# A change to a kernel

A Trainium2 kernel in raw Bass. Each change is traced through the code before it is run; then its result is given, and at the end why.

## The inputs

From the reference program:

~~~python
D_MODEL = 1024
BATCH = 1
SEQ = 256
DEPTH = 1
N_MIXERS = 4
RMS_EPS = 1e-6
N_MOD = 6
SB_HEADS = 16
SB_HEAD_DIM = D_MODEL // SB_HEADS
SB_QBLOCK = 128
GLA_HEADS = 4
GLA_DK = D_MODEL // (2 * GLA_HEADS)
GLA_DV = D_MODEL // GLA_HEADS
GLA_GATE_RANK = 16
GLA_GATE_TAU = 16.0
GLA_CHUNK = 64
GLA_IN = 2 * GLA_HEADS * GLA_DK + 2 * GLA_HEADS * GLA_DV + GLA_GATE_RANK
CONV_WIDTH = 3
DIL_PATTERNS = ((128, 1), (512, 4), (2048, 16))
DIL_GROUPS = len(DIL_PATTERNS)
DIL_HEADS = 8
DIL_HEAD_DIM = 64
DIL_QBLOCK = 128
MOE_GROUPS = 4
MOE_PER_GROUP = 8
MOE_EXPERTS = MOE_GROUPS * MOE_PER_GROUP
MOE_TOPK = 2
MOE_D_FF = D_MODEL // 2
MOE_BLOCK = 128
N_SB = (DEPTH + 3) // N_MIXERS
N_GLA = (DEPTH + 2) // N_MIXERS
N_CONV = (DEPTH + 1) // N_MIXERS
N_DIL = DEPTH // N_MIXERS
CHUNK = 64
M_HEADS = 4
M_HEAD_DIM = D_MODEL // M_HEADS
M_WIDTH = M_HEADS * M_HEAD_DIM
CONV_K = 4
SGU_BLOCK = 128
SGU_GROUPS = 4
SGU_WIDTH = D_MODEL
SGU_GROUP_DIM = SGU_WIDTH // SGU_GROUPS
def setup_inputs(seed=0):
    out = dict(first_inputs(seed))
    for name, value in second_inputs(seed + 1).items():
        if name != "x":
            out[name + "_2"] = value
    return out
def setup_inputs(seed=0):
    import zlib
    import numpy as np
    out = dict(_drawn_inputs(seed))
    spreads = {}
    factors = {'ada_b': 3.695,
     'norm_g': 4.145,
     'moe_b_grp': 8.0,
     'moe_b_exp': 8.0,
     'mlstm_conv_b_2': 8.0,
     'mlstm_b_igate_2': 200.0,
     'mlstm_head_norm_g_2': 4.508,
     'sgu_norm_g_2': 4.004,
     'sgu_norm_b_2': 30.099,
     'ffn2_norm_g_2': 3.111}
    for name, (base, spread) in spreads.items():
        noise = np.random.default_rng([zlib.crc32(name.encode()), seed]).standard_normal(out[name].shape)
        drawn = base * np.exp(spread * noise) if base else spread * noise
        out[name] = __import__('jax').numpy.asarray(drawn.astype(out[name].dtype))
    for name, factor in factors.items():
        out[name] = (out[name] * factor).astype(out[name].dtype)
    return out
~~~

## The kernel

This version passes the check below. Parts that the changes do not touch are left out, as marked.

~~~python
from contextlib import ExitStack
import concourse.bass as bass
from concourse import mybir
FP32 = mybir.dt.float32
INT32 = mybir.dt.int32
F32R = mybir.dt.float32r
ALU = mybir.AluOpType
ACT = mybir.ActivationFunctionType
AX = mybir.AxisListType.X
P = 128
D = 1024
T = 256
NT = T // P
KD = D // P
NB = 512
RMS_EPS = 1e-6
LN_EPS = 1e-5
HEADS, DH = 16, 64
BLK = 3 * P
GROUPS, EXPERTS, FF_E = 4, 32, 512
CAP = 32
EG = P // CAP
NEG = EXPERTS // EG
# ... lines 24 to 27 left out
MH, MD = 4, 256
# ... lines 29 to 36 left out
class BankPlan:
    def __init__(self):
        self.uses, self.emptied, self.filled, self.turn = {}, [0] * 8, [0] * 8, 0
    def use(self, name, bank=None, fills=1):
        if bank is None:
            bank = self.turn % 8
            self.turn += 1
        self.uses[name] = (bank, self.emptied[bank], self.filled[bank])
        self.emptied[bank] += 1
        self.filled[bank] += fills
def plan_banks():
    plan = BankPlan()
    def transposes(j):
        for tt in range(NT):
            for half in range(2):
                plan.use(("T", j, tt, half))
    for j in range(5):
        if j < 4:
            plan.use(("ada", j))
        if j:
            plan.use(("mod", j - 1))
    transposes(0)
    for u in range(4):
        for i in range(2):
            plan.use(("qk", u, i))
    for u in range(2):
        for tt in range(NT):
            plan.use(("v", u, tt))
    for h in range(HEADS + 2 * SKEW):
        if h < HEADS:
# ... lines 67 to 75 stand in the diff
        for tt in range(NT):
# ... lines 77 to 82 stand in the diff
        for j in range(FF // 256):
            plan.use(("gate", n, j), bank=2 * (j % 2))
            plan.use(("up", n, j), bank=2 * (j % 2) + 1)
        for i in range(4):
            plan.use(("down", n, i), bank=4 + i)
    transposes(2)
    plan.use(("cols",))
    ffn(0)
    plan.turn = 0
    transposes(3)
    plan.use(("if",))
    for u in range(4):
        for i in range(2):
            plan.use(("cq", u, i))
        if u == 0:
            plan.use(("B",))
        if u == 2:
            plan.use(("uT",))
        if u == 3:
            plan.use(("Mbc", 0))
            plan.use(("Mbc", 1))
            plan.use(("Mt",))
            plan.use(("ws",))
    for u in range(2):
        for tt in range(NT):
            plan.use(("mv", u, tt))
    for u in range(4):
        for tt in range(NT):
            plan.use(("mz", u, tt))
        plan.use(("s", u))
    for u in range(2):
        for h in (2 * u, 2 * u + 1):
            for tt in range(NT):
                plan.use(("num", h, tt))
        for tt in range(NT):
            plan.use(("mo", u, tt))
    for u in range(2):
        for tt in range(NT):
            plan.use(("mgm", u, tt))
    for tt in range(NT):
        for half in range(2):
            plan.use(("sv", tt, half))
    for u in range(2):
        for tt in range(NT):
            plan.use(("mgs", u, tt))
    transposes(4)
    for u in range(2):
        for tt in range(NT):
            plan.use(("mout", u, tt))
    transposes(5)
    ffn(1)
    return plan.uses
# ... lines 135 to 145 left out
def build_program(nc, x_in, c_in, ada_w, ada_b, norm_g, final_g, sb_w_in, sb_w_out, moe_w_grp, moe_b_grp,
                  moe_w_exp, moe_b_exp, moe_w_gate, moe_w_up, moe_w_down, ffn1_norm_g, ffn1_w_in, ffn1_w_out,
                  mix_norm_g, w_mix_in, conv_w, conv_b, b_igate, b_fgate, head_g, sgu_g, sgu_b, sgu_w_s,
                  sgu_b_s, w_mix_out, ffn2_norm_g, ffn2_w_in, ffn2_w_out, final2_g, out):
    uses = plan_banks()
    ctx = ExitStack()
    with ctx:
        def place(name, offset, shape, dt=FP32):
# ... lines 154 to 156 left out
            assert offset + size <= REST_END, name
            return nc.alloc_sbuf_tensor_at(name, [shape[0], size], dt, offset=BASE + 4 * offset), size
        def sb(name, shape, dt=FP32):
            t, size = place(name, at[0], shape, dt)
            at[0] += -(-size // 8) * 8
            assert at[0] <= REST, (name, at)
            return shaped(t[:], shape[1:])
# ... lines 164 to 169 left out
        def area(name, offset, *sizes, dt=FP32):
            return shaped(place(name, offset, [P, *sizes], dt)[0][:], sizes)
# ... lines 172 to 174 left out
        TAIL, TAIL_END, REST, REST_END = RING_B * SLOT, RING_A * SLOT, 32792, 53192
        at = [TAIL_END]
        x = sb("x", [P, NT, D])
        hn_at = at[0]
        hn = sb("hn", [P, NT, D])
        gain0 = sb("gain0", [P, D])
        gain1 = sb("gain1", [P, D])
        ident = sb("ident", [P, P])
        neg_ge = sb("neg_ge", [P, P])
        neg_ones = sb("neg_ones", [P, P])
        ones = sb("ones", [P, P])
        lt = sb("lt", [P, P])
        le = sb("le", [P, P])
        pick = sb("pick", [MH, MH, P])
        iota = sb("iota", [P, EXPERTS])
        iotam = sb("iotam", [P, EXPERTS])
        ccol = sb("ccol", [P, 2, KD])
        ss = sb("ss", [P, 7, NT])
        eps = sb("eps", [P, 2])
        rs = sb("rs", [P, 7, NT])
        wr = sb("wr", [P, KD, GROUPS + EXPERTS])
        rbias = sb("rbias", [P, GROUPS + EXPERTS])
        gbias = sb("gbias", [P, 2 * MH])
        wif = sb("wif", [P, KD, 2 * MH])
        assert P == 2 * NT * EXPERTS
        strip = sb("strip", [P, P])
        posm, gw = (strip[:, i * NT * EXPERTS:(i + 1) * NT * EXPERTS].rearrange("p (a e) -> p a e", a=NT)
                    for i in range(2))
        maxcount = sb("maxcount", [1, 1], INT32)
        rows84 = sb("rows84", [84, P])
        psum = ctx.enter_context(nc.psum_tensor("psum", [P, 8, NB], FP32))
        ring = area("ring", 0, TAIL_END)
        hT = area("hT", REST, KD, T)
        oT = hT
        modb = area("modb", REST + 2048, 6, D)
        qkT = area("qkT", REST + 8192, 2 * KD, T)
        vtok = area("vtok", REST + 12288, NT, D)
        att_az = area("att_az", REST + 14336, 4, BLK)
        att_sp = area("att_sp", REST + 15872, 4, BLK)
        att_a = area("att_a", REST + 17408, 4, BLK)
        crep = area("crep", REST + 18944, KD, CAP)
        early_at = [REST + 14336, REST + 2048 + 2 * D]
        ewh = [area(f"ewh{i}", early_at[i], HALF, dt=F32R) for i in range(2)]
        ewl = [area(f"el{i}", early_at[i] + HALF, HALF, dt=F32R) for i in range(2)]
        ehTh = area("ehTh", REST, KD, T, dt=F32R)
        ehTl = area("ehTl", hn_at, KD, T, dt=F32R)
        adp = area("adp", REST + 19200, 2, NB)
        m_sel = area("m_sel", REST + 8192, NT, EG, CAP)
        m_wsel = area("m_wsel", REST + 8448, NT, EG, CAP)
        m_xT = area("m_xT", REST + 8704, KD, P)
        m_wT = area("m_wT", REST + 9728, NT, P)
        m_sg = area("m_sg", REST + 9984, FF_E)
        m_h = area("m_h", REST + 10496, FF_E)
        m_hT = area("m_hT", REST + 11008, KF_E, P)
        m_y = area("m_y", REST + 11520, D)
# ... lines 230 to 236 left out
        assert TAIL + 6 * HALF <= TAIL_END
        actTh = area("actTh", REST, NF, T, dt=F32R)
        actTl = area("actTl", REST + 5632, NF, T, dt=F32R)
        sil = area("sil", REST + 11264, 2, NB)
        prod = area("prod", REST + 12288, 2, NB)
        mqkT = area("mqkT", REST, 2 * KD, T)
        sig_o = area("sig_o", REST, NT, D)
        sig_gm = area("sig_gm", REST + 2048, NT, D)
        conv = area("conv", REST + 4096, 2, NB)
        sdec = area("sdec", REST + 4096, 2, BLK)
        vx = area("vx", REST + 5120, NT, MH, MD + 1)
        zu = area("zu", REST + 7176, NT, D)
        wrows = area("wrows", REST + 7176, SG, P)
        zv = area("zv", REST + 9224, NT, D)
        decay = area("decay", REST + 11272, MH, BLK)
        wsT = area("wsT", REST + 12808, SG, P)
        gain_sg = area("gain_sg", REST + 13320, D)
        gain_sb = area("gain_sb", REST + 14344, D)
        wifh = area("wifh", REST + 15368, KD, 2 * MH, dt=F32R)
        wifl = area("wifl", REST + 15432, KD, 2 * MH, dt=F32R)
        small = area("small", REST + 15496, 800)
        mT = small[0:MH, 536:536 + T]
        assert REST + 15496 + 800 <= HOLE
# ... lines 260 to 275 left out
        x_in_s, c_in_s, ada_b_s, rt_s, colrow_s, ws_s, if_s, gsg_s, out_s = (sem(n) for n in (
            "x_landed", "c_landed", "ada_b_landed", "router_landed", "colrows_landed", "ws_landed", "if_landed",
            "gain_sg_landed", "out_stored"))
        gain_in = [sem(f"gain_landed{i}") for i in range(8)]
        part_s = sem("ada_part")
        hTh_s = sem("hT_high")
        ada_b2_s = sem("ada_b_rest_landed")
# ... lines 283 to 292 left out
        dve_s, act_s, pool_s = sem("dve_steps"), sem("act_steps"), sem("pool_steps")
# ... lines 294 to 313 left out
        def await_unit_used(eng, unit):
            kind, u = unit
            if kind == "qkv":
                eng.wait_ge(early_l, 2 * (u + 1))
            else:
                await_full(eng, {"ada": ("ada", u), "out": ("out", u, 1)}[kind])
# ... lines 320 to 328 left out
        def filled(ins, name):
            ins.then_inc(bank_full[uses[name][0]], 1)
        def await_full(eng, name, nth=1):
            b, _, f = uses[name]
            eng.wait_ge(bank_full[b], f + nth)
            return psum[:, b, :]
        def emptied(ins, name):
            ins.then_inc(bank_free[uses[name][0]], 1)
        def await_copied(eng, name):
# ... lines 338 to 344 stand in the diff
                    "gm": 6 * D + 2 * MH, "gs": 7 * D + 2 * MH}
        mix_units = [("q", 0), ("q", 1), ("k", 0), ("k", 1), ("v", 0), ("v", 1), ("z", 2), ("z", 3),
                     ("z", 0), ("z", 1), ("o", 0), ("o", 1), ("gm", 0), ("gm", 1), ("gs", 0), ("gs", 1)]
        n_in, n_out = FF // 256, -(-NF // 4)
        units_b = [("in", 0, j) for j in range(n_in)] + [("down", 0, j) for j in range(n_out)]
# ... lines 350 to 411 left out
        mixin_v = w_mix_in[0].rearrange("(k p) n -> p k n", p=P)
# ... lines 413 to 422 left out
        def _(sp):
            def load_k(slot, view, cols, landed):
                dst = by_k(slot)
                for a in range(2):
                    sp.dma_start(dst[:, 4 * a:4 * a + 4, :], view[:, 4 * a:4 * a + 4, cols:cols + NB])\
                      .then_inc(landed, 16)
            for n, (kind, j) in enumerate(units_a):
                if n >= RING_A:
                    await_unit_used(sp, units_a[n - RING_A])
                view = {"ada": ada_v, "qkv": sbin_v, "out": sbout_v}[kind]
                load_k(slot_a(n), view, j * NB, wa_in[n % RING_A])
            def expert_units(first, g, it, S, landed):
                for u in range(UNITS_PER_GROUP):
                    n = first + u
                    if S is main and isinstance(it, int) and u < RING_A:
                        await_unit_used(sp, units_a[NA - RING_A + u])
# ... lines 439 to 466 left out
            for n, unit in enumerate(units_b):
# ... lines 468 to 486 left out
                elif unit[0] == "mix":
                    load_k(dst, mixin_v, mix_cols[unit[1]] + NB * unit[2], s)
                else:
                    load_k(dst, mixout_v, NB * unit[1], s)
        @block.gpsimd
        def _(pool):
            chain = Chain(pool, pool_s)
            g = nc.gpsimd
            for t, v in ((ident, 0.0), (neg_ge, -1.0), (lt, 1.0), (le, 1.0), (pick, 0.0), (strip, 0.0)):
                last = chain.step(g.memset(t, v))
            g.memset(neg_ones, -1.0).then_inc(consts, 1)
            g.memset(ones, 1.0).then_inc(consts, 1)
# ... lines 499 to 509 left out
            g.affine_select(out=pick, in_=pick, compare_op=ALU.not_equal, fill=1.0, base=0,
                            pattern=[[-1, MH], [0, P]], channel_multiplier=1).then_inc(consts, 1)
            for e in range(EG):
                chain.link(g.affine_select(out=strip, in_=strip, compare_op=ALU.not_equal, fill=1.0, base=-CAP * e,
                                           pattern=[[0, P]], channel_multiplier=1))
            g.iota(iota, pattern=[[1, EXPERTS]], base=0, channel_multiplier=0,
                   allow_small_or_imprecise_dtypes=True).then_inc(consts, 1)
            g.iota(iotam, pattern=[[1, EXPERTS]], base=-64, channel_multiplier=0,
# ... lines 518 to 523 left out
            for h in range(HEADS + SKEW):
                if h < HEADS:
# ... lines 526 to 534 left out
            for h in range(MH):
# ... lines 536 to 539 left out
            pool.wait_ge(gain_in[5], 16)
            for tt in range(NT):
                for u in range(2):
                    await_copied(pool, ("mo", u, tt))
                g.tensor_tensor(out=sig_o[:, tt, :], in0=sig_o[:, tt, :], in1=gain1, op=ALU.mult).then_inc(gg_s, 1)
            for u in range(2):
                sl = slice(NB * u, NB * u + NB)
                for tt in range(NT):
                    pool.wait_ge(gg_s, tt + 1)
                    await_copied(pool, ("mgm", u, tt))
# ... lines 550 to 552 left out
        def _(act):
            a = nc.scalar
            chain = Chain(act, act_s)
            def row(v):
                return v.partition_broadcast(P)
            act.dma_start(ccol[:, 0, :], c_in[0].rearrange("(p k) -> p k", k=KD)).then_inc(c_in_s, 16)
            act.dma_start(x, x_in[0].rearrange("(t p) d -> p t d", p=P)).then_inc(x_in_s, 16)
            modb_row = modb.rearrange("p a d -> p (a d)")[0:1, :]
            act.dma_start(modb_row[:, 0:2 * D], ada_b[0:1, 0:2 * D]).then_inc(ada_b_s, 16)
            act.dma_start(gain0, row(norm_g[0, 0])).then_inc(gain_in[0], 16)
            act.wait_ge(c_in_s, 16)
            a.activation(ccol[:, 1, :], ccol[:, 0, :], ACT.Silu).then_inc(c_silu, 1)
            def squares(i, tiles=range(NT)):
# ... lines 566 to 569 left out
                for tt in tiles:
                    if 1 <= i <= 3:
                        act.wait_ge(x_ready, NT * (i - 1) + tt + 1)
                    elif i:
                        await_copied(act, {4: ("down", 0, 2 * tt + 1), 5: ("mout", 1, tt), 6: ("down", 1, 2 * tt + 1)}[i])
                    a.activation(hn[:, tt, :], x[:, tt, :], ACT.Square, scale=D ** -0.5, accum_out=ss[:, i, tt:tt + 1])\
# ... lines 576 to 581 left out
                act.wait_ge(var_ready, n + 1)
                a.activation(var, var, ACT.Sqrt, bias=eps[:, 1:2]).then_inc(inv_ready, 1)
            def transposed(j):
                for half in range(2):
                    b = await_full(act, ("T", j, 0, half))
                    emptied(a.activation(hT[:, 4 * half:4 * half + 4, 0:P], by_k(b, 4), ACT.Copy),
# ... lines 588 to 605 stand in the diff
                if h >= 2:
                    await_early_used(act, h - 2)
                a.activation(early_half(h, ewh), early_raw(h), ACT.Copy).then_inc(early_h, 1)
            early_high(0)
            early_high(1)
            for tt in range(NT):
                for half in range(2):
                    b = await_full(act, ("T", 0, tt, half))
                    a.activation(ehTh[:, 4 * half:4 * half + 4, P * tt:P * tt + P], by_k(b, 4), ACT.Copy)\
# ... lines 615 to 620 stand in the diff
                emptied(a.activation(qkT[:, 4 * u:4 * u + 2, :], by_k(b, 2), ACT.Copy,
                                     scale=DH ** -0.5 if u < 2 else 1.0), ("qk", u, 0))
                early_high(2 * u + 3)
            early_high(10)
            early_high(11)
            await_early_used(act, 11)
            act.dma_start(modb_row[:, 2 * D:], ada_b[0:1, 2 * D:]).then_inc(ada_b2_s, 16)
            a.preload_act_table_set("natural_log_exp_and_others")
            for h in range(HEADS + SKEW + 1):
                if h < HEADS:
# ... lines 631 to 637 left out
                if h >= SKEW + 1:
                    g = h - SKEW - 1
                    await_copied(act, ("z", g))
# ... lines 641 to 646 left out
            act.dma_start(gain1, row(ffn1_norm_g[0])).then_inc(gain_in[3], 16)
# ... lines 648 to 651 left out
            a.activation(route[:, 64:128], route[:, 64:128], ACT.Exp).then_inc(r_exp, 1)
            def expert_copies(it, S):
                act.wait_ge(S.x_full, it + 1)
                a.activation(m_xT[:, 0:4, :], by_k(psum[:, 0, :], 4), ACT.Copy).then_inc(S.xa, 1)
                await_units(act, S, it, KD)
# ... lines 657 to 662 stand in the diff
            act.wait_ge(r_done, 1)
            longest = act.value_load(maxcount, min_val=0, max_val=T)
            with act.If(longest > CAP):
                with act.Fori(0, ROUNDS - 1) as r:
                    with act.If(longest > (r + 1) * CAP):
# ... lines 668 to 672 left out
            def split_to(limit):
                while given[0] < min(limit, len(halves)):
# ... lines 675 to 683 left out
                    if units_b[n] == ("down", units_b[n][1], n_out - 1):
                        assert NF - 4 * (n_out - 1) == 2
                    a.activation(dst, src, ACT.Copy).then_inc(split_h, 1)
# ... lines 687 to 692 left out
            def high_of_hT():
                for tt in range(NT):
                    for half in range(2):
                        b = await_full(act, ("T", turn[0], tt, half))
                        a.activation(hTh[:, 4 * half:4 * half + 4, P * tt:P * tt + P], by_k(b, 4), ACT.Copy)\
# ... lines 698 to 700 left out
            def ffn(n):
                def silu(j):
# ... lines 703 to 705 left out
                    emptied(a.activation(sil[:, j % 2, :], b, ACT.Silu), ("gate", n, j))
                def high(j):
                    act.wait_ge(prod_s, n * n_in + j + 1)
                    a.activation(actTh[:, 2 * j:2 * j + 2, :], by_k(prod[:, j % 2, :], 2), ACT.Copy)\
# ... lines 710 to 721 left out
            act.dma_start(gain0, row(mix_norm_g[0])).then_inc(gain_in[4], 16)
            high_of_hT()
            b = await_full(act, ("cols",))
            emptied(a.activation(cols, b[:, 0:84], ACT.Copy), ("cols",))
            act.wait_ge(if_s, 48)
            a.activation(wifh, wif, ACT.Copy).then_inc(wif_s, 1)
            act.dma_start(gain1, row(head_g[0])).then_inc(gain_in[5], 16)
# ... lines 729 to 732 left out
            act.dma_start(gain_sg, row(sgu_g[0])).then_inc(gsg_s, 16)
            act.dma_start(gain_sb, row(sgu_b[0])).then_inc(gsg_s, 16)
            act.dma_start(gain0, row(ffn2_norm_g[0])).then_inc(gain_in[6], 16)
# ... lines 736 to 752 left out
            def qk_silu(n):
                await_copied(act, ("cq", n // 2, n % 2))
# ... lines 755 to 763 left out
            def decays():
                for i in range(2):
                    await_copied(act, ("Mbc", i))
                    for h in (2 * i, 2 * i + 1):
                        a.activation(decay[:, h, :], decay[:, h, :], ACT.Exp, scale=-1.0).then_inc(d_s, 1)
                await_copied(act, ("Mt",))
                a.activation(small[:, 160:168], small[:, 160:168], ACT.Exp, scale=-1.0).then_inc(em_s, 1)
            def copies(name, u, dst, func, tiles=(0, 1)):
                for tt in tiles:
                    b = await_full(act, (name, u, tt))
                    emptied(a.activation(dst(tt), b, func), (name, u, tt))
            def part(t, u):
                return lambda tt: t[:, tt, NB * u:NB * u + NB]
            def spatial_weights():
                b = await_full(act, ("ws",))
                emptied(a.activation(wsT, by_k(b, 4), ACT.Copy), ("ws",))
            def v_copy(u):
                b = await_full(act, ("mv", u, 0))
                emptied(a.activation(vx[:, 0, 2 * u:2 * u + 2, 0:MD], by_k(b, 2), ACT.Copy), ("mv", u, 0))
            def heads(u):
                for h in (2 * u, 2 * u + 1):
                    for tt in range(NT):
                        b = await_full(act, ("num", h, tt))
                        a.activation(hm[:, tt, MD * h:MD * h + MD], b[:, 0:MD], ACT.Copy)
                        emptied(a.activation(small[:, 432 + 2 * h + tt:433 + 2 * h + tt], b[:, MD:MD + 1], ACT.Copy),
# ... lines 789 to 808 left out
            act.dma_start(gain1, row(final2_g)).then_inc(gain_in[7], 16)
# ... lines 810 to 820 left out
        def _(dve):
# ... lines 822 to 824 left out
            def norm(i, gain, shift=None, dst=hn, ready=None, tiles=range(NT)):
                for tt in tiles:
                    dve.wait_ge(rs_ready, NT * i + tt + 1)
                    link(v.reciprocal(rs[:, i, tt:tt + 1], rs[:, i, tt:tt + 1]))
                    ins = v.scalar_tensor_tensor(dst[:, tt, :], x[:, tt, :], rs[:, i, tt:tt + 1], gain,
                                                 ALU.mult, ALU.mult)
                    if shift is not None:
                        link(ins)
                        ins = v.tensor_tensor(dst[:, tt, :], dst[:, tt, :], shift, ALU.add)
                    ins.then_inc(hn_ready if ready is None else ready, 1)
            def transposed(j):
                for half in range(2):
                    b = await_full(dve, ("T", j, 1, half))
                    emptied(v.tensor_copy(hT[:, 4 * half:4 * half + 4, P:T], by_k(b, 4)), ("T", j, 1, half))
            dve.wait_ge(c_silu, 1)
            v.tensor_copy(crep, ccol[:, 1, :].unsqueeze(2).to_broadcast([P, KD, CAP])).then_inc(c_rep, 1)
            def ada_part(j):
                b = await_full(dve, ("ada", j))
                if j >= 2:
                    await_full(dve, ("mod", j - 2))
                emptied(v.tensor_copy(adp[:, j % 2, :], b), ("ada", j))
                await_copied(dve, ("ada", j))
                r = adp[0:1, j % 2, :]
                v.tensor_tensor(r, r, modb[0:1, j // 2, NB * (j % 2):NB * (j % 2) + NB], ALU.add).then_inc(part_s, 1)
            def ada_sum(j):
                b = await_full(dve, ("mod", j))
                emptied(v.tensor_copy(modb[:, j // 2, NB * (j % 2):NB * (j % 2) + NB], b), ("mod", j))
            dve.wait_ge(ada_b_s, 16)
            for j in range(5):
                if j < 4:
                    ada_part(j)
                if j:
                    ada_sum(j - 1)
            await_copied(dve, ("mod", 3))
            dve.wait_ge(gain_in[0], 16)
            link(v.scalar_tensor_tensor(modb[:, 1, :], modb[:, 1, :], 1.0, gain0, ALU.add, ALU.mult))
            norm(0, modb[:, 1, :], modb[:, 0, :])
            await_full(dve, ("T", 0, 1, 1))
            for tt in range(NT):
                for half in range(2):
# ... lines 865 to 867 left out
                    emptied(v.tensor_tensor(ehTl[sl], by_k(b, 4), ehTh[sl].bitcast(FP32), ALU.subtract),
# ... lines 869 to 875 left out
            for u in range(4):
                early_rest(2 * u + 2)
                b = await_full(dve, ("qk", u, 1))
                emptied(v.tensor_scalar(qkT[:, 4 * u + 2:4 * u + 4, :], by_k(b, 2),
                                        DH ** -0.5 if u < 2 else 1.0, None, ALU.mult), ("qk", u, 1))
                early_rest(2 * u + 3)
            for u in range(2):
                if u == 0:
                    early_rest(10)
                for tt in range(NT):
                    b = await_full(dve, ("v", u, tt))
                    emptied(v.tensor_copy(vtok[:, tt, NB * u:NB * u + NB], b), ("v", u, tt))
                if u == 0:
                    early_rest(11)
            dve.wait_ge(ada_b2_s, 16)
# ... lines 891 to 897 left out
            for h in range(HEADS + 2 * SKEW + 2):
                if 1 <= h <= HEADS:
                    softplus_head(h - 1)
                if SKEW + 1 <= h <= HEADS + SKEW:
                    g = h - SKEW - 1
                    b = await_full(dve, ("z", g), 2)
# ... lines 904 to 919 stand in the diff
                for tt in range(NT):
                    b = await_full(dve, ("out", u, tt))
                    step = adp[:, tt, :]
                    ins = v.tensor_tensor(step, b, modb[:, 2, NB * u:NB * u + NB], ALU.mult)
                    emptied(ins, ("out", u, tt))
                    await_copied(dve, ("out", u, tt))
                    part = x[:, tt, NB * u:NB * u + NB]
                    ins = v.tensor_tensor(part, part, step, ALU.add)
                    if u == 1:
                        ins.then_inc(x_ready, 1)
                        norm(1, modb[:, 4, :], modb[:, 3, :], tiles=[tt])
# ... lines 931 to 937 left out
            gl_e = rt(0, NT, GROUPS)
            ex = rt(64, NT, EXPERTS)
            logit = rt(128, NT, 36)
            gl, el = logit[:, :, 0:GROUPS], logit[:, :, GROUPS:]
            ohg, t4, negm = rt(208, NT, GROUPS), rt(216, NT, GROUPS), rt(224, NT, GROUPS)
            one_of = rt(240, NT, EXPERTS)
            pm, t32 = rt(304, NT, EXPERTS), rt(368, NT, EXPERTS)
            oh1, oh2, chosen = rt(432, NT, EXPERTS), rt(496, NT, EXPERTS), rt(560, NT, EXPERTS)
# ... lines 946 to 949 left out
            def wide8(s):
                return s.unsqueeze(3).to_broadcast([P, NT, GROUPS, EXPERTS // GROUPS])
            def by_group(s):
                return s.rearrange("p a (g e) -> p a g e", g=GROUPS)
            dve.wait_ge(rt_s, 64)
            b = await_full(dve, ("router", 0))
            ins = v.tensor_tensor(logit, b[:, 0:P].rearrange("p (a n) -> p a n", a=NT)[:, :, 0:36],
                                  rbias.unsqueeze(1).to_broadcast([P, NT, 36]), ALU.add)
            emptied(ins, ("router", 0))
            await_copied(dve, ("router", 0))
# ... lines 960 to 966 left out
            first_max(ohg, gl, gmax, GROUPS, t4)
            v.tensor_tensor(gl_e, gl, wide(gmax, GROUPS), ALU.subtract).then_inc(r_diff, 1)
# ... lines 969 to 972 left out
            v.tensor_tensor(ex, t32, wide(emax, EXPERTS), ALU.subtract).then_inc(r_diff, 1)
# ... lines 974 to 978 left out
            link(v.tensor_tensor(one_of, ex, wide(esum, EXPERTS), ALU.mult))
            link(v.tensor_tensor(by_group(pm), by_group(one_of), wide8(t4), ALU.add))
            first_max(oh1, pm, p1, EXPERTS, t32)
            link(v.scalar_tensor_tensor(pm, oh1, -4.0, pm, ALU.mult, ALU.add))
            first_max(oh2, pm, p2, EXPERTS, t32)
# ... lines 984 to 989 left out
            link(v.tensor_tensor(gw, oh1, wide(p1, EXPERTS), ALU.mult))
            link(v.tensor_tensor(t32, oh2, wide(p2, EXPERTS), ALU.mult))
            link(v.tensor_tensor(gw, gw, t32, ALU.add))
            b = await_full(dve, ("router", 1))
# ... lines 994 to 996 left out
            ins = v.scalar_tensor_tensor(posm, b[:, 0:64].rearrange("p (a n) -> p a n", a=NT), 1.0, chosen,
                                         ALU.add, ALU.mult)
            emptied(ins, ("router", 1))
            await_copied(dve, ("router", 1))
            link(v.tensor_scalar(posm, posm, -1.0, None, ALU.add))
            def expert_steps(g, it, S, steps):
# ... lines 1003 to 1007 left out
                v.tensor_tensor(m_sel, slots, per_slot(posm), ALU.is_equal).then_inc(S.steps, 1)
                dve.wait_ge(S.steps, steps)
                v.tensor_tensor(m_wsel, m_sel, per_slot(gw), ALU.mult).then_inc(S.sel, 1)
# ... lines 1011 to 1016 left out
                for half in range(2):
                    sl = slice(NB * half, NB * half + NB)
                    v.tensor_tensor(m_y[:, sl], psum[:, 6 + half, :], modb[:, 5, sl], ALU.mult).then_inc(S.y, 1)
                dve.wait_ge(S.c_full, it + 1)
                for tt in range(NT):
                    for half in range(2):
                        part = x[:, tt, NB * half:NB * half + NB]
# ... lines 1024 to 1029 stand in the diff
            longest = dve.value_load(maxcount, min_val=0, max_val=T)
            with dve.If(longest > CAP):
                dve.sem_inc(over.acc, 1)
                with dve.Fori(0, ROUNDS - 1) as r:
                    with dve.If(longest > (r + 1) * CAP):
                        v.tensor_scalar(posm, posm, float(-CAP), None, ALU.add).then_inc(over.steps, 1)
# ... lines 1036 to 1039 left out
            dve.sem_inc(x_ready, NT)
            dve.wait_ge(gain_in[2], 16)
# ... lines 1042 to 1055 left out
            def rest_of_hT():
                for tt in range(NT):
                    for half in range(2):
# ... lines 1059 to 1062 left out
                        emptied(v.tensor_tensor(hTl[sl], by_k(b, 4), hTh[sl].bitcast(FP32), ALU.subtract), name)
                turn[0] += 1
            def ffn(n):
                def product(j):
                    await_copied(dve, ("gate", n, j))
# ... lines 1068 to 1070 left out
                    emptied(v.tensor_tensor(prod[:, j % 2, :], sil[:, j % 2, :], b, ALU.mult), ("up", n, j))
                    await_copied(dve, ("up", n, j))
                    dve.sem_inc(prod_s, 1)
# ... lines 1074 to 1084 left out
            def down(n, tt):
                for half in range(2):
                    name = ("down", n, 2 * tt + half)
                    b = await_full(dve, name)
                    part = x[:, tt, NB * half:NB * half + NB]
                    emptied(v.scalar_tensor_tensor(part, b, 0.5, part, ALU.mult, ALU.add), name)
            norm(2, gain0, dst=x, ready=x_ready)
            dve.wait_ge(gain_in[3], 16)
            norm(3, gain1)
# ... lines 1094 to 1096 left out
            v.tensor_tensor(wifl, wif, wifh.bitcast(FP32), ALU.subtract).then_inc(wif_s, 1)
            ffn(0)
            dve.wait_ge(gain_in[4], 16)
# ... lines 1100 to 1110 left out
            uT = small[0:MH, 168:168 + T]
            mix0 = at_b["mix", "q", 0]
            def gates_in():
                dve.wait_ge(if_s, 48)
                b = await_full(dve, ("if",))
                ins = v.tensor_tensor(gates, b[:, 0:16].rearrange("p (a n) -> p a n", a=NT),
                                      gbias.unsqueeze(1).to_broadcast([P, NT, 2 * MH]), ALU.add)
                emptied(ins, ("if",))
                await_copied(dve, ("if",))
                v.scalar_tensor_tensor(fabs3, gates[:, :, MH:], -1.0, gates[:, :, MH:], ALU.mult, ALU.max)\
                 .then_inc(zf_s, 1)
                dve.wait_ge(fl_s, 1)
                v.scalar_tensor_tensor(lf, gates[:, :, MH:], 0.0, fabs3, ALU.min, ALU.subtract).then_inc(lf_s, 1)
            def conv_pair(u):
                for k in range(1, CONV_K):
                    for i in range(2):
# ... lines 1127 to 1131 left out
                        for f in range(2):
# ... lines 1133 to 1135 left out
                            ins = v.scalar_tensor_tensor(o, b[:, T * f:T * f + T - k], w, o, ALU.mult, ALU.add)
                        if k == CONV_K - 1:
                            emptied(ins, ("cq", u, i))
# ... lines 1139 to 1144 left out
            def running():
                b = await_full(dve, ("B",))
                emptied(v.tensor_copy(b8, b[:, 0:8].rearrange("p (a n) -> p a n", a=NT)), ("B",))
                await_copied(dve, ("B",))
                v.tensor_tensor(u8, gates[:, :, 0:MH], b8, ALU.subtract).then_inc(u_s, 1)
            def maxima():
                b = await_full(dve, ("uT",))
                emptied(v.tensor_copy(uT, b[0:MH, 0:T]), ("uT",))
                await_copied(dve, ("uT",))
# ... lines 1154 to 1181 left out
            def spatial_stats():
                for tt in range(NT):
                    for u in range(2):
                        await_copied(dve, ("mz", u, tt))
# ... lines 1186 to 1205 left out
            def head_stats():
                for n in range(8):
                    await_copied(dve, ("num", n // 2, n % 2))
# ... lines 1209 to 1230 left out
            def spatial_out():
                for tt in range(NT):
                    for half in range(2):
                        b = await_full(dve, ("sv", tt, half))
                        for i in range(2):
                            s = 2 * half + i
                            part = zu[:, tt, SGC * s:SGC * s + SGC]
                            ins = v.scalar_tensor_tensor(part, b[:, SGC * i:SGC * i + SGC], cols[:, 80 + s:81 + s],
                                                         part, ALU.add, ALU.mult)
                        emptied(ins, ("sv", tt, half))
            def merge(u):
                sl = slice(NB * u, NB * u + NB)
                for tt in range(NT):
                    await_copied(dve, ("sv", tt, u))
                    await_copied(dve, ("mgs", u, tt))
                    link(v.tensor_tensor(zu[:, tt, sl], zu[:, tt, sl], zv[:, tt, sl], ALU.mult))
                    ins = v.tensor_tensor(hn[:, tt, sl], hn[:, tt, sl], zu[:, tt, sl], ALU.add)
# ... lines 1248 to 1260 left out
            def spatial_mask():
                await_copied(dve, ("ws",))
# ... lines 1263 to 1275 left out
            def mixed(u, tt):
                b = await_full(dve, ("mout", u, tt))
                part = x[:, tt, NB * u:NB * u + NB]
                emptied(v.tensor_tensor(part, part, b, ALU.add), ("mout", u, tt))
            step(mix0 + 16, lambda: mixed(0, 0), lambda: mixed(0, 1))
            split_to(first_half[mix0 + 18] + 1)
            dve.wait_ge(gain_in[6], 16)
# ... lines 1283 to 1287 left out
            dve.wait_ge(gain_in[7], 16)
            for tt in range(NT):
                down(1, tt)
                norm(6, gain1, tiles=[tt])
        @block.tensor
        def _(pe):
            t = nc.tensor
            def transposes(j, tiles=range(NT)):
                for tt in tiles:
                    pe.wait_ge(hn_ready, NT * j + tt + 1)
                    for half in range(2):
# ... lines 1299 to 1302 left out
                        filled(last, ("T", j, tt, half))
            def await_hT(j):
                for tt in range(NT):
                    for half in range(2):
                        await_copied(pe, ("T", j, tt, half))
# ... lines 1308 to 1333 left out
            def token_unit(names, w, src, between=None):
                for tt, name in enumerate(names):
# ... lines 1336 to 1341 left out
                    filled(last, name)
            def split_feature_unit(names, take, src):
                for name in names:
# ... lines 1345 to 1351 left out
                    filled(last, name)
            def split_token_unit(names, take, src):
                banks = [open_bank(pe, name) for name in names]
                for i in range(2):
                    h, uh, ul, done = take()
                    uh, ul = by_k(uh, 4), by_k(ul, 4)
                    for tt in range(NT):
# ... lines 1359 to 1362 left out
                        if i == 1:
                            filled(last, names[tt])
                    done(h, last)
            def ada(j):
                w = landed_a(("ada", j))
                b = open_bank(pe, ("ada", j))
                for k in range(KD):
                    e = k % EG
                    last = t.matmul(b[CAP * e:CAP * e + CAP, :], crep[:, k, :], w[:, k, :],
                                    start=(k < EG), stop=(k >= EG))
                filled(last, ("ada", j))
# ... lines 1374 to 1380 stand in the diff
                if j < 4:
                    ada(j)
                if j:
                    ada_sum(j - 1)
            transposes(0)
# ... lines 1386 to 1390 left out
            for u in range(4):
                for i in range(2):
                    await_copied(pe, ("qk", u, i))
            for u in range(2):
                for tt in range(NT):
                    await_copied(pe, ("v", u, tt))
            for h in range(HEADS + 2 * SKEW):
                if h < HEADS:
# ... lines 1399 to 1404 left out
                    filled(last, ("z", h))
                if SKEW <= h < HEADS + SKEW:
# ... lines 1407 to 1413 left out
                    filled(last, ("z", g))
                if h >= 2 * SKEW:
                    g = h - 2 * SKEW
                    po = DH * (g % 2)
                    b = open_bank(pe, ("o", g // 2)) if g % 2 == 0 else bank(("o", g // 2))
                    pe.wait_ge(z_am, g + 1)
                    w = att_a[:, g % 4, :]
                    t.matmul(b[po:po + DH, 0:T], vtok[:, 0, DH * g:DH * g + DH], w[:, 0:T], start=True, stop=False)
# ... lines 1422 to 1430 stand in the diff
            for u in range(2):
                token_unit([("out", u, 0), ("out", u, 1)], landed_a(("out", u)), oT,
                           (lambda: transposes(1, [0])) if u == 1 else None)
            pe.wait_ge(rt_s, 64)
            b = open_bank(pe, ("router", 0))
            for tt in range(NT):
                if tt:
                    transposes(1, [tt])
                for half in range(2):
                    await_copied(pe, ("T", 1, tt, half))
                for k in range(KD):
# ... lines 1442 to 1447 stand in the diff
            t.matmul(b[:, 0:32], lt, chosen[:, 0, :], start=True, stop=True)
            t.matmul(b[:, 32:64], ones, chosen[:, 0, :], start=True, stop=False)
            t.matmul(b[:, 32:64], lt, chosen[:, 1, :], start=False, stop=True)
            t.matmul(b[:, 64:96], ones, chosen[:, 0, :], start=True, stop=False)
            last = t.matmul(b[:, 64:96], ones, chosen[:, 1, :], start=False, stop=True)
            filled(last, ("router", 1))
            for name in [("T", 1, tt, i) for tt in range(NT) for i in range(2)] + [("router", 0), ("router", 1)]:
                await_copied(pe, name)
            def expert_group(it, S, first, landed):
# ... lines 1457 to 1482 left out
                for f in range(KF_E):
# ... lines 1484 to 1486 left out
                    for half in range(2):
                        for e in range(EG):
                            last = t.matmul(psum[CAP * e:CAP * e + CAP, 6 + half, :], m_hT[:, f, CAP * e:CAP * e + CAP],
                                            w[:, e, NB * half:NB * half + NB], start=(f == 0), stop=(f == KF_E - 1))
                    last.then_inc(S.used, 1)
                for half in range(2):
                    pe.wait_ge(S.y, 2 * it + (half + 1))
                    for tt in range(NT):
                        last = t.matmul(psum[:, 2 * tt + half, :], m_wT[:, tt, :], m_y[:, NB * half:NB * half + NB],
# ... lines 1496 to 1501 left out
            with pe.If(longest > CAP):
                pe.sem_inc(over.used, RING_A)
# ... lines 1504 to 1511 left out
            pe.wait_ge(colrow_s, 48)
            b = open_bank(pe, ("cols",))
            filled(t.transpose(b[:, 0:84], rows84, ident[0:84, 0:84]), ("cols",))
            def ffn(n):
                for j in range(n_in):
                    banks = [open_bank(pe, (kind, n, j)) for kind in ("gate", "up")]
                    for f in range(2):
                        h, uh, ul, _ = next_half()
                        for i, kind in enumerate(("gate", "up")):
# ... lines 1521 to 1523 left out
                            if f == 1:
                                filled(last, (kind, n, j))
                        half_done(h, last)
                banks = [open_bank(pe, ("down", n, i)) for i in range(4)]
                def down(c, tt, weights):
                    uh, ul = by_k(weights[0], 2), by_k(weights[1], 2)
                    for half in range(2):
                        tok, col = slice(P * tt, P * tt + P), slice(NB * half, NB * half + NB)
                        last = product(banks[2 * tt + half], (actTh[:, c, tok], actTl[:, c, tok]),
                                       (uh[:, c % 2, col], ul[:, c % 2, col]), c == 0, c == NF - 1)
                        if c == NF - 1:
                            filled(last, ("down", n, 2 * tt + half))
# ... lines 1536 to 1554 left out
            filled(last, ("if",))
            lf = small[:, 120:128].rearrange("p (a n) -> p a n", a=NT)
            u8 = small[:, 128:136].rearrange("p (a n) -> p a n", a=NT)
            for u in range(4):
                split_feature_unit([("cq", u, 0), ("cq", u, 1)], next_half, (hTh, hTl))
                if u == 0:
# ... lines 1561 to 1563 left out
                    t.matmul(b[:, 4:8], ones, lf[:, 0, :], start=True, stop=False)
                    filled(t.matmul(b[:, 4:8], le, lf[:, 1, :], start=False, stop=True), ("B",))
                if u == 2:
                    b = open_bank(pe, ("uT",))
                    pe.wait_ge(u_s, 1)
                    t.transpose(b[0:MH, 0:P], u8[:, 0, :], ident)
# ... lines 1570 to 1599 left out
            for u in range(2):
                for tt in range(NT):
                    await_copied(pe, ("mv", u, tt))
            for u in range(2):
                for h in (2 * u, 2 * u + 1):
                    await_copied(pe, ("s", h))
# ... lines 1606 to 1652 left out
~~~

## The check

Each version is built for the chip and then run in the instruction-level simulator with its race detector on. The run must end, and the outputs must be finite and agree with the reference within bounds. A version can fail by a data race, a semaphore race, a deadlock, NaN or inf, wrong values, a read of memory that it has not written, or a refusal by the build. The simulator fills memory that was never written with NaN and refuses most reads of bytes that still belong to an earlier tile.

## Change 1, to the kernel above

~~~diff
--- before.py
+++ after.py
@@ -67,9 +67,9 @@
             plan.use(("z", h), bank=h % 4, fills=2)
         if h >= 2 * SKEW and h % 2 == 0:
             plan.use(("o", h // 2 - SKEW), bank=4 + (h // 2) % 2, fills=0)
-        if h < HEADS and h % 2 == 1:
+        if h < 12 and h % 2 == 1:
             plan.use(("ada", 4 + h // 2), bank=6)
-        if 3 <= h <= HEADS + 1 and h % 2 == 1:
+        if 3 <= h <= 13 and h % 2 == 1:
             plan.use(("mod", 4 + h // 2 - 1), bank=7)
     plan.turn = 0
     for u in range(2):
@@ -77,6 +77,9 @@
             plan.use(("out", u, tt))
     transposes(1)
     plan.use(("router", 0))
+    for kind in ("ada", "mod"):
+        for j in (10, 11):
+            plan.use((kind, j))
     plan.use(("router", 1))
     def ffn(n):
         plan.turn = 0
@@ -338,7 +341,8 @@
             b, n, _ = uses[name]
             eng.wait_ge(bank_free[b], n + 1)
         units_a = [("ada", j) for j in range(4)] + [("qkv", j) for j in range(6)]
-        units_a += [("ada", j) for j in range(4, 12)] + [("out", j) for j in range(2)]
+        units_a += [("ada", j) for j in range(4, 10)] + [("out", j) for j in range(2)]
+        units_a += [("ada", j) for j in (10, 11)]
         at_a = {u: n for n, u in enumerate(units_a)}
         NA = len(units_a)
         mix_cols = {"q": 0, "k": D, "v": 2 * D, "o": 3 * D, "z": 4 * D + 2 * MH,
@@ -588,18 +592,6 @@
                             ("T", j, 0, half))
             act.wait_ge(consts, 11)
             squares(0)
-            act.dma_start(gain1, row(norm_g[0, 1])).then_inc(gain_in[1], 16)
-            with nc.allow_non_contiguous_dma(reason="36 router columns"):
-                act.dma_start(wr[:, :, 0:GROUPS], moe_w_grp[0].rearrange("(k p) n -> p k n", p=P)).then_inc(rt_s, 16)
-                act.dma_start(wr[:, :, GROUPS:], moe_w_exp[0].rearrange("(k p) n -> p k n", p=P)).then_inc(rt_s, 16)
-                act.dma_start(wif, mixin_v[:, :, 4 * D:4 * D + 2 * MH]).then_inc(if_s, 16)
-            act.dma_start(rbias[:, 0:GROUPS], row(moe_b_grp[0])).then_inc(rt_s, 16)
-            act.dma_start(rbias[:, GROUPS:], row(moe_b_exp[0])).then_inc(rt_s, 16)
-            act.dma_start(gbias[:, 0:MH], row(b_igate[0])).then_inc(if_s, 16)
-            act.dma_start(gbias[:, MH:], row(b_fgate[0])).then_inc(if_s, 16)
-            act.dma_start(rows84[0:64, :], conv_w[0].rearrange("j (f p) -> (j f) p", p=P)).then_inc(colrow_s, 16)
-            act.dma_start(rows84[64:80, :], conv_b[0].rearrange("(f p) -> f p", p=P)).then_inc(colrow_s, 16)
-            act.dma_start(rows84[80:84, :], sgu_b_s[0]).then_inc(colrow_s, 16)
             def early_high(h):
                 n = at_a["qkv", h // 2]
                 act.wait_ge(wa_in[n % RING_A], 32 * (n // RING_A + 1))
@@ -615,6 +607,18 @@
                      .then_inc(early_hT, 1)
             act.wait_ge(hn_ready, NT)
             act.dma_start(gain0, row(final_g)).then_inc(gain_in[2], 16)
+            act.dma_start(gain1, row(norm_g[0, 1])).then_inc(gain_in[1], 16)
+            with nc.allow_non_contiguous_dma(reason="36 router columns"):
+                act.dma_start(wr[:, :, 0:GROUPS], moe_w_grp[0].rearrange("(k p) n -> p k n", p=P)).then_inc(rt_s, 16)
+                act.dma_start(wr[:, :, GROUPS:], moe_w_exp[0].rearrange("(k p) n -> p k n", p=P)).then_inc(rt_s, 16)
+                act.dma_start(wif, mixin_v[:, :, 4 * D:4 * D + 2 * MH]).then_inc(if_s, 16)
+            act.dma_start(rbias[:, 0:GROUPS], row(moe_b_grp[0])).then_inc(rt_s, 16)
+            act.dma_start(rbias[:, GROUPS:], row(moe_b_exp[0])).then_inc(rt_s, 16)
+            act.dma_start(gbias[:, 0:MH], row(b_igate[0])).then_inc(if_s, 16)
+            act.dma_start(gbias[:, MH:], row(b_fgate[0])).then_inc(if_s, 16)
+            act.dma_start(rows84[0:64, :], conv_w[0].rearrange("j (f p) -> (j f) p", p=P)).then_inc(colrow_s, 16)
+            act.dma_start(rows84[64:80, :], conv_b[0].rearrange("(f p) -> f p", p=P)).then_inc(colrow_s, 16)
+            act.dma_start(rows84[80:84, :], sgu_b_s[0]).then_inc(colrow_s, 16)
             for u in range(4):
                 early_high(2 * u + 2)
                 b = await_full(act, ("qk", u, 0))
@@ -657,6 +661,14 @@
                 a.activation(m_sg, psum[:, 4, :], ACT.Silu).then_inc(S.sg, 1)
                 act.wait_ge(S.hT_full, it + 1)
                 a.activation(m_hT, by_k(psum[:, 2, :], 4), ACT.Copy).then_inc(S.hT, 1)
+            for j in (10, 11):
+                b = await_full(act, ("ada", j))
+                emptied(a.activation(adp[:, j % 2, :], b, ACT.Copy), ("ada", j))
+                await_copied(act, ("ada", j))
+                act.sem_inc(part_s, 1)
+            for j in (10, 11):
+                b = await_full(act, ("mod", j))
+                emptied(a.activation(modb[:, 5, NB * (j % 2):NB * (j % 2) + NB], b, ACT.Copy), ("mod", j))
             a.preload_act_table_set("silu_and_others")
             with act.Fori(0, NEG) as g:
                 expert_copies(g, main)
@@ -904,16 +916,16 @@
                     if g >= 4:
                         dve.wait_ge(z_o, g - 3)
                     emptied(v.tensor_scalar(att_a[:, g % 4, :], b[:, 0:BLK], 0.0, None, ALU.min), ("z", g))
-                if 2 <= h <= HEADS and h % 2 == 0:
+                if 2 <= h <= 12 and h % 2 == 0:
                     ada_part(4 + h // 2 - 1)
-                if 4 <= h <= HEADS + 2 and h % 2 == 0:
+                if 4 <= h <= 14 and h % 2 == 0:
                     ada_sum(4 + h // 2 - 2)
                 if h >= 2 * SKEW + 2 and h % 2 == 0:
                     p = h // 2 - SKEW - 1
                     b = bank(("o", p))
                     dve.wait_ge(z_o, 2 * p + 2)
                     emptied(v.tensor_copy(oT[:, p, :], b[:, 0:T]), ("o", p))
-            await_copied(dve, ("mod", 11))
+            await_copied(dve, ("mod", 9))
             dve.wait_ge(gain_in[1], 16)
             link(v.scalar_tensor_tensor(modb[:, 4, :], modb[:, 4, :], 1.0, gain1, ALU.add, ALU.mult))
             for u in range(2):
@@ -1024,6 +1036,7 @@
                         last = v.tensor_tensor(part, part, psum[:, 2 * tt + half, :], ALU.add)
                 last.then_inc(S.acc, 1)
                 dve.wait_ge(S.acc, it + 2)
+            await_copied(dve, ("mod", 11))
             dve.sem_inc(main.acc, 1)
             with dve.Fori(0, NEG) as g:
                 expert_steps(g, g, main, g + 1)
@@ -1374,7 +1387,11 @@
             def ada_sum(j):
                 b = open_bank(pe, ("mod", j))
                 pe.wait_ge(part_s, j + 1)
-                filled(t.matmul(b, strip, adp[:, j % 2, :], start=True, stop=True), ("mod", j))
+                last = t.matmul(b, strip, adp[:, j % 2, :], start=True, stop=(j < 10))
+                if j >= 10:
+                    last = t.matmul(b, ones[0:1, :], modb[0:1, j // 2, NB * (j % 2):NB * (j % 2) + NB],
+                                    start=False, stop=True)
+                filled(last, ("mod", j))
             pe.wait_ge(consts, 11)
             pe.wait_ge(c_rep, 1)
             for j in range(5):
@@ -1422,9 +1439,9 @@
                     last = t.matmul(b[po:po + DH, P:T], vtok[:, 1, DH * g:DH * g + DH], w[:, T:BLK],
                                     start=False, stop=True)
                     last.then_inc(z_o, 1)
-                if h < HEADS and h % 2 == 1:
+                if h < 12 and h % 2 == 1:
                     ada(4 + h // 2)
-                if 3 <= h <= HEADS + 1 and h % 2 == 1:
+                if 3 <= h <= 13 and h % 2 == 1:
                     ada_sum(4 + h // 2 - 1)
             for p in range(KD):
                 await_copied(pe, ("o", p))
@@ -1442,6 +1459,11 @@
                     last = t.matmul(b[:, 64 * tt:64 * tt + 36], hT[:, k, P * tt:P * tt + P], wr[:, k, :],
                                     start=(k == 0), stop=(k == KD - 1))
             filled(last, ("router", 0))
+            for j in (10, 11):
+                ada(j)
+            pe.wait_ge(ada_b2_s, 16)
+            for j in (10, 11):
+                ada_sum(j)
             chosen = route[:, 560:560 + NT * EXPERTS].rearrange("p (a n) -> p a n", a=NT)
             b = open_bank(pe, ("router", 1))
             pe.wait_ge(r_sel, 1)
~~~

### Trace

1. The hunks, in order.
   - Plan, head loop: `ada` uses on bank 6 now stop at h=11 (j=4..9), `mod` uses on bank 7 at h=13 (j=4..9).
   - Plan, after `("router", 0)`: four new uses, ada 10, ada 11, mod 10, mod 11.
   - `units_a`: ada 10 and 11 move behind the two `out` units.
   - Scalar: the loads of gain1, wr, wif, rbias, gbias and rows84 move from after `squares(0)` to after `hn_ready >= NT`.
   - Scalar, before the expert loop: copies ada 10/11 to `adp`, increments `part_s`, copies mod 10/11 to `modb[:, 5]`.
   - Vector, head loop: bounds 12 and 14. The wait becomes `("mod", 9)`, and `("mod", 11)` is awaited before `main.acc`.
   - Tensor `ada_sum`: for j>=10, a second matmul with `ones[0:1, :]` and the bias row of `modb`.
   - Tensor, head loop: bounds 12 and 13. After router 0 come ada(10), ada(11), a wait on `ada_b2_s`, then ada_sum(10), ada_sum(11).

2. Head-loop indices. Plan and tensor use h=1,3,..,11, giving 4+h//2 = 4..9. Sums use h=3,..,13, giving 4+1-1=4 up to 4+6-1=9. Vector parts use h=2..12, giving 4..9, and vector sums h=4..14, giving 4+2-2=4 up to 4+7-2=9. All four agree, so the uses and fills of banks 6 and 7 match the plan.

3. Banks after the heads. `plan.turn = 0`: out takes 0..3, transposes(1) takes 4..7, router 0 takes bank 0, ada 10 bank 1, ada 11 bank 2, mod 10 bank 3, mod 11 bank 4, router 1 bank 5. For each bank, the tensor engine opens its uses in that order. Bank 4 last held T(1,0,0), awaited as copied before the router product. Scalar empties ada and mod once each and each is filled once, so the counts agree.

4. Can the ring stall? There are still 4+6+6+2+2 = 20 units. `TAIL_END = RING_A * SLOT` with REST at 32792 suggests six slots of 4096 words; then ada 10 is unit 18 and waits for unit 12, ada 6, used in the head loop. The tensor engine takes units in the same new order: ada 9, out 0, out 1, ada 10, ada 11. The expert loads wait through `units_a[NA - RING_A + u]`, which now ends with ada 10 and 11, covered by the `("ada", u)` wait. No cycle appears.

5. Can the new scalar waits deadlock? They follow the Exp that increments `r_exp`. That Exp depends on vector's `r_diff`, which depends on router 0 being full. The tensor engine fills router 0 before ada(10). It then waits `part_s >= 11`, which scalar supplies after the copy of ada 10. Vector need not pass router 1 for this. The chain ends.

6. `part_s`. Vector increments it ten times (j=0..9), and the tensor engine has seen 10 before ada_sum(9). Scalar supplies 11 and 12, after `await_copied` of its own copies. ada_sum(10) needs 11, ada_sum(11) needs 12. The thresholds are met only by the intended increments.

7. `adp`. Scalar writes `adp[:, 0, :]` for j=10. Vector last used that buffer as `step` in the out loop, for tile 0 and u=1. The add that reads it increments `x_ready`; squares, norm, transposes and ada(10) follow before scalar sees the bank full. `adp[:, 1, :]` follows the same route through tile 1. The earlier tensor reads end before vector's wait on mod 9. Ordered.

8. Bias arithmetic. `strip` holds 1.0 in rows 0, 32, 64 and 96, so strip.T @ adp adds the four partial rows and broadcasts them. The second matmul has K=1, both operands starting at partition 0, 512 columns and `start=False`, so it adds the bias to every partition. The bias row is landed by `ada_b2_s`. Scalar overwrites `modb[:, 5, 0:512]` only after mod 10 is full, and ada_sum(11) reads the other half. fp32 operands and one bank are legal. Values are right provided `strip` still holds its pattern.

9. Who else writes `strip`? The declaration gives `posm, gw = (strip[:, i * NT * EXPERTS:...])`. NT*EXPERTS = 64, so `posm` is strip columns 0..63 and `gw` is columns 64..127. Before the change every strip read was finished ahead of the router arithmetic, since vector awaited `("mod", 11)` before the out loop. Now vector awaits only `("mod", 9)` there, and two strip reads, ada_sum(10) and ada_sum(11), come after router 0.

10. Does anything hold vector's writes back until those reads finish?
   - `posm`: written after `await_full(dve, ("router", 1))`. The router 1 matmuls follow ada_sum(11) in the tensor queue, and the Trainium skill's TensorE page states that matmuls complete in program order. That write is ordered.
   - `gw`: written by `link(v.tensor_tensor(gw, oh1, wide(p1, EXPERTS), ALU.mult))` and `link(v.tensor_tensor(gw, gw, t32, ALU.add))`, both printed before the router 1 wait. Their inputs, apart from `gw` itself, come from route scratch. Preceding waits reach back to router 0 full and the Exp results.
   The Exp increment comes before scalar's copy of ada 10, so it says nothing about ada_sum.

11. Could a left-out vector wait before `gw` (lines 984 to 989) close this? Those lines are unchanged. The only vector wait added after router 0 is `await_copied(dve, ("mod", 11))`, just before the expert loop and after both `gw` writes. Tensor progress past router 0 was previously signalled by router 1, whose wait stands after `gw`. `r_sel` goes the other way, from vector to tensor. So no path runs from the strip reads to the `gw` writes.

12. Nor is there a path the other way. ada_sum(10) and ada_sum(11) wait on `ada_b2_s`, `part_s` and bank freedom, all independent of `gw`; the wait on `r_sel` comes later. So the vector write of strip[:, 64:128] and the tensor read of all 128 strip columns are unordered both ways. If the write lands first, output partitions 64..127 of mod 10 and mod 11 are formed from gate weights, giving finite wrong values as well.

13. Remaining places.
   - Moved loads: gain1, wr, rbias, gbias, wif and rows84 are each still read behind `gain_in[1]`, `rt_s`, `if_s` or `colrow_s`, and have their own space.
   - `crep` lies at REST+18944..19200, below `adp`. The placement of `route` is in left-out lines, so nothing is claimed on it.
   - `modb[:, 5]` is read by vector in `expert_steps`, after the new mod 11 wait.
   - Scalar's mod copies precede its expert copies, and `main.acc` follows the vector wait on mod 11.

14. Weighing. Deadlock, bank counts, semaphore thresholds and the bias matmul close. One fault stands: vector's `gw` writes overlap the `strip` operand of the delayed ada_sum(10) and ada_sum(11) with no semaphore between them. It is present on every schedule as an unordered pair, whereas the wrong values depend on timing. The forecast is a data race on the upper half of `strip`.

Verdict before the run: it fails with a data race (chance of passing: 4 in 100).

### Result

The version failed with a data race.

~~~text
RaceCondition: Single-core race (core 0)
WRITE(strip_70) without proper synchronization with prior op READ(strip_70) which is PE instruction #781, but this WRITE is only synchronized with PE instructions through #762.
Prior Instruction I-3878 :  PE Matmult wait:S[ada_part]>=12 out=[dt.float32@psum_set+2048:[[4096, 128], [1, 512]]] in=[dt.float32@adp_88_set+512:[[1024, 128], [1, 512]], dt.float32@strip_70_set:[[128, 128], [1, 128]]] start_tensor_calc=True stop_tensor_calc=False tile_size=(128, 128) tile_position=(0, 0) 
Current Instruction I-2062 : DVE TensorTensor wait:S[dve_steps]>=40 out=[dt.float32@strip_70_set+64:[[128, 128], [1, 64]]] in=[dt.float32@route_97_set+432:[[704, 128], [1, 64]], dt.float32@route_97_set+660:[[704, 128], [1, 2], [0, 32]]] op=AluOpType.mult  update:S[dve_steps]++1
~~~

## Trying a fix

Steps 9 to 12 found this. `strip_70_set+64` is `gw`, written from `route_97_set+432` (`oh1`); the prior read, PE #781 with `ada_part>=12` and `adp_88_set+512`, is the first matmul of ada_sum(11), while the write is synchronized only through #762. The writer needs a wait on `("mod", 11)` being full.

~~~diff
--- before.py
+++ after.py
@@ -1000,4 +1000,5 @@
             link(v.tensor_tensor(p1, p1, den, ALU.mult))
             link(v.tensor_tensor(p2, p2, den, ALU.mult))
+            await_full(dve, ("mod", 11))
             link(v.tensor_tensor(gw, oh1, wide(p1, EXPERTS), ALU.mult))
             link(v.tensor_tensor(t32, oh2, wide(p2, EXPERTS), ALU.mult))
~~~

The last matmul of ada_sum(11) fills mod 11 after both late strip reads, so both `gw` writes and the later `posm` write follow them. The new wait needs `part_s` 12 from scalar, whose copies follow the Exp results vector has already supplied, and needs neither `r_sel` nor `gw`; no cycle appears. Bank 4 is next filled in ffn(0), by the same tensor queue, so the count is safe. The remaining risk is a hidden clash of the late ada work in left-out lines. Chance of passing: 88 in 100.

The patched version passed the check.

The run confirms that the wait closes the race without a deadlock; it was not run on a chip. It cures the fault, covering the mod 10 read as well by queue order. It gives up the overlap of the three `gw` operations with the late ada work; the `posm` write needed no mending. The phrase "the Exp results vector has already supplied" in the reasoning for the fix is wrong: scalar runs the Exp, and vector supplies its input and signals it through `r_diff`.

## Why change 1 failed

A write must be ordered after every earlier read of its bytes by another engine, by a wait on that read or on something that follows its completion; the rule comes from the message and the code. In the passing kernel `await_copied(dve, ("mod", 11))` stood before the out loop, so every matmul reading `strip` had finished before any router arithmetic.

A chip could be harmed too: the engines are unsynchronized without a semaphore by the Trainium skill's overview, and an early write puts gate weights into output partitions 64 to 127.

The trace in hindsight. The forecast before the run was right, and steps 9, 10 and 12 hold and decided it. The write was unordered against the mod 10 read too, since no wait on vector lay between; the message names only the mod 11 read.

Step 11 reasoned across left-out lines 984 to 989, and the message's count of synchronized PE instructions settles that doubt. Step 4 inferred six slots of 4096 words from constants whose definitions are not printed. Step 13 left the place of `route` open.

The patched version passed with the moved loads, the plan and the bias matmul unchanged, so the doubts closed in steps 2 to 8 did not fail in the simulator. No second fault was named.

To carry over. When a change delays the last read of a constant operand, list every name that is a view of its bytes and check that each later write through those names is still ordered after that read, directly or through a later event. A wait that is weakened or moved may have been the only thing protecting such an alias.
